# Start-up of the first layer: loading and transposing x in three parts through four PSUM banks, with the first gate product begun between the parts

A Trainium2 kernel in raw Bass, reviewed for correctness before it was run.

## The reference

~~~python
import jax, jax.numpy as jnp
from jax import lax
import numpy as np
D_MODEL = 1024
BATCH = 1
SEQ = 512
DEPTH = 2
CHUNK = 64
LEFT_CHUNKS = 8
BAND = LEFT_CHUNKS + 1
N_HEADS = 16
HEAD_DIM = D_MODEL // N_HEADS
D_ATT = N_HEADS * HEAD_DIM
REL_CLIP = 128
N_REL = 2 * REL_CLIP + 1
D_RNN = ((4 * D_MODEL // 3 + 127) // 128) * 128
RNN_BLOCKS = 16
RNN_BLOCK_DIM = D_RNN // RNN_BLOCKS
CONV_WIDTH = 4
LRU_C = 8.0
D_FF = ((8 * D_MODEL // 3 + 127) // 128) * 128
EPS = 1e-6
IN_SPLITS = (D_RNN, 2 * D_RNN, 2 * D_RNN + D_ATT, 2 * D_RNN + 2 * D_ATT,
             2 * D_RNN + 3 * D_ATT, 2 * D_RNN + 3 * D_ATT + D_MODEL)
D_IN = 2 * D_RNN + 3 * D_ATT + 2 * D_MODEL
kernel_name = "hybrid_rglru_chunkattn_macaron"
def rms_norm(x, g):
    xf = x.astype(jnp.float32)
    ms = jnp.mean(xf * xf, axis=-1, keepdims=True)
    return (xf * lax.rsqrt(ms + EPS) * g.astype(jnp.float32)).astype(x.dtype)
def swiglu(h, w_gate, w_up, w_down):
    return (jax.nn.silu(h @ w_gate) * (h @ w_up)) @ w_down
def causal_depthwise_conv(x, w, b):
    S = x.shape[1]
    xp = jnp.pad(x, ((0, 0), (CONV_WIDTH - 1, 0), (0, 0)))
    out = b
    for j in range(CONV_WIDTH):
        out = out + xp[:, j:j + S] * w[j]
    return out
def block_diag_linear(x, w, b):
    B, S, _ = x.shape
    xb = x.reshape(B, S, RNN_BLOCKS, RNN_BLOCK_DIM)
    return jnp.einsum('bshi,hij->bshj', xb, w).reshape(B, S, D_RNN) + b
def rg_lru(x, w_a, b_a, w_x, b_x, lam):
    r = jax.nn.sigmoid(block_diag_linear(x, w_a, b_a).astype(jnp.float32))
    i = jax.nn.sigmoid(block_diag_linear(x, w_x, b_x).astype(jnp.float32))
    log_a = -LRU_C * r * jax.nn.softplus(-lam.astype(jnp.float32))
    a = jnp.exp(log_a)
    inp = jnp.sqrt(-jnp.expm1(2.0 * log_a)) * (i * x.astype(jnp.float32))
    def combine(left, right):
        a_l, b_l = left
        a_r, b_r = right
        return a_l * a_r, a_r * b_l + b_r
    _, h = lax.associative_scan(combine, (a, inp), axis=1)
    return h.astype(x.dtype)
def rel_bias_index():
    q_pos = np.arange(CHUNK)[:, None]
    k_pos = np.arange(BAND * CHUNK)[None, :] - LEFT_CHUNKS * CHUNK
    return np.clip(q_pos - k_pos, -REL_CLIP, REL_CLIP) + REL_CLIP
def chunked_attention(q, k, v, rel_table):
    B, S, H, Dh = q.shape
    N = S // CHUNK
    qc = q.reshape(B, N, CHUNK, H, Dh)
    pad = ((0, 0), (LEFT_CHUNKS, 0), (0, 0), (0, 0), (0, 0))
    kp = jnp.pad(k.reshape(B, N, CHUNK, H, Dh), pad)
    vp = jnp.pad(v.reshape(B, N, CHUNK, H, Dh), pad)
    band_idx = np.arange(N)[:, None] + np.arange(BAND)[None, :]
    kb = kp[:, band_idx].reshape(B, N, BAND * CHUNK, H, Dh)
    vb = vp[:, band_idx].reshape(B, N, BAND * CHUNK, H, Dh)
    valid = np.repeat(band_idx >= LEFT_CHUNKS, CHUNK, axis=1)
    bias = rel_table.astype(jnp.float32)[:, rel_bias_index()]
    s = jnp.einsum('bnqhd,bnkhd->bhnqk', qc, kb).astype(jnp.float32) * (HEAD_DIM ** -0.5)
    s = s + bias[None, :, None]
    s = jnp.where(valid[None, None, :, None, :], s, -1e30)
    p = jax.nn.softmax(s, axis=-1).astype(v.dtype)
    o = jnp.einsum('bhnqk,bnkhd->bnqhd', p, vb)
    return o.reshape(B, S, H * Dh)
def setup_inputs(seed: int = 0) -> dict:
    key = jax.random.key(seed)
    ks = jax.random.split(key, 32)
    nrm = lambda k, shape, scale: jax.random.normal(k, shape, jnp.float32) * scale
    gain = lambda k, shape: 1.0 + 0.02 * jax.random.normal(k, shape, jnp.float32)
    u = jax.random.uniform(ks[9], (DEPTH, D_RNN), jnp.float32, minval=0.9, maxval=0.999)
    a0 = u ** (1.0 / LRU_C)
    return {
        "x": nrm(ks[0], (BATCH, SEQ, D_MODEL), 1.0),
        "norm_ffn1": gain(ks[1], (DEPTH, D_MODEL)),
        "ffn1_w_gate": nrm(ks[2], (DEPTH, D_MODEL, D_FF), D_MODEL ** -0.5),
        "ffn1_w_up": nrm(ks[3], (DEPTH, D_MODEL, D_FF), D_MODEL ** -0.5),
        "ffn1_w_down": nrm(ks[4], (DEPTH, D_FF, D_MODEL), D_FF ** -0.5),
        "norm_mix": gain(ks[5], (DEPTH, D_MODEL)),
        "w_in": nrm(ks[6], (DEPTH, D_MODEL, D_IN), D_MODEL ** -0.5),
        "gate_bias": nrm(ks[7], (DEPTH, 2 * D_MODEL), 0.01),
        "conv_w": nrm(ks[8], (DEPTH, CONV_WIDTH, D_RNN), CONV_WIDTH ** -0.5),
        "conv_b": nrm(ks[10], (DEPTH, D_RNN), 0.01),
        "rg_w_a": nrm(ks[11], (DEPTH, RNN_BLOCKS, RNN_BLOCK_DIM, RNN_BLOCK_DIM), RNN_BLOCK_DIM ** -0.5),
        "rg_b_a": nrm(ks[12], (DEPTH, D_RNN), 0.01),
        "rg_w_x": nrm(ks[13], (DEPTH, RNN_BLOCKS, RNN_BLOCK_DIM, RNN_BLOCK_DIM), RNN_BLOCK_DIM ** -0.5),
        "rg_b_x": nrm(ks[14], (DEPTH, D_RNN), 0.01),
        "rg_lambda": jnp.log(a0) - jnp.log1p(-a0),
        "w_up_a": nrm(ks[15], (DEPTH, D_RNN, D_MODEL), D_RNN ** -0.5),
        "q_gain": gain(ks[16], (DEPTH, HEAD_DIM)),
        "k_gain": gain(ks[17], (DEPTH, HEAD_DIM)),
        "rel_table": nrm(ks[18], (DEPTH, N_HEADS, N_REL), 0.1),
        "w_up_b": nrm(ks[19], (DEPTH, D_ATT, D_MODEL), D_ATT ** -0.5),
        "w_out": nrm(ks[20], (DEPTH, D_MODEL, D_MODEL), D_MODEL ** -0.5),
        "norm_ffn2": gain(ks[21], (DEPTH, D_MODEL)),
        "ffn2_w_gate": nrm(ks[22], (DEPTH, D_MODEL, D_FF), D_MODEL ** -0.5),
        "ffn2_w_up": nrm(ks[23], (DEPTH, D_MODEL, D_FF), D_MODEL ** -0.5),
        "ffn2_w_down": nrm(ks[24], (DEPTH, D_FF, D_MODEL), D_FF ** -0.5),
    }
def reference(x, norm_ffn1, ffn1_w_gate, ffn1_w_up, ffn1_w_down, norm_mix, w_in, gate_bias,
              conv_w, conv_b, rg_w_a, rg_b_a, rg_w_x, rg_b_x, rg_lambda, w_up_a,
              q_gain, k_gain, rel_table, w_up_b, w_out,
              norm_ffn2, ffn2_w_gate, ffn2_w_up, ffn2_w_down):
    B, S, _ = x.shape
    for l in range(DEPTH):
        x = x + 0.5 * swiglu(rms_norm(x, norm_ffn1[l]), ffn1_w_gate[l], ffn1_w_up[l], ffn1_w_down[l])
        h = rms_norm(x, norm_mix[l])
        proj = h @ w_in[l]
        xr, yr, q, k, v, g_a, g_b = jnp.split(proj, IN_SPLITS, axis=-1)
        hr = rg_lru(causal_depthwise_conv(xr, conv_w[l], conv_b[l]),
                    rg_w_a[l], rg_b_a[l], rg_w_x[l], rg_b_x[l], rg_lambda[l])
        y_a = (jax.nn.gelu(yr) * hr) @ w_up_a[l]
        qh = rms_norm(q.reshape(B, S, N_HEADS, HEAD_DIM), q_gain[l])
        kh = rms_norm(k.reshape(B, S, N_HEADS, HEAD_DIM), k_gain[l])
        vh = v.reshape(B, S, N_HEADS, HEAD_DIM)
        y_b = chunked_attention(qh, kh, vh, rel_table[l]) @ w_up_b[l]
        gates = jnp.concatenate([g_a, g_b], axis=-1) + gate_bias[l]
        gate_a = jax.nn.sigmoid(gates[..., :D_MODEL])
        gate_b = jax.nn.sigmoid(gates[..., D_MODEL:])
        x = x + (gate_a * y_a + gate_b * y_b) @ w_out[l]
        x = x + 0.5 * swiglu(rms_norm(x, norm_ffn2[l]), ffn2_w_gate[l], ffn2_w_up[l], ffn2_w_down[l])
    return x
_drawn_inputs = setup_inputs
def setup_inputs(seed=0):
    import zlib
    import numpy as np
    out = dict(_drawn_inputs(seed))
    spreads = {}
    factors = {'norm_ffn1': 4.392,
     'norm_mix': 5.79,
     'gate_bias': 8.0,
     'rg_b_a': 23.293,
     'rg_b_x': 8.0,
     'q_gain': 8.0,
     'k_gain': 8.0,
     'rel_table': 7.362,
     'norm_ffn2': 4.984,
     'conv_b': 3.129}
    for name, (base, spread) in spreads.items():
        noise = np.random.default_rng([zlib.crc32(name.encode()), seed]).standard_normal(out[name].shape)
        drawn = base * np.exp(spread * noise) if base else spread * noise
        out[name] = __import__('jax').numpy.asarray(drawn.astype(out[name].dtype))
    for name, factor in factors.items():
        out[name] = (out[name] * factor).astype(out[name].dtype)
    return out
~~~

## The kernel before

This version passed the check below.

Parts that the change does not touch are left out, as marked.

~~~python
from contextlib import ExitStack
import numpy as np
import concourse.bass as bass
from concourse import mybir
F32, F32R = mybir.dt.float32, mybir.dt.float32r
ACT, ALU = mybir.ActivationFunctionType, mybir.AluOpType
P = 128
D, S, DEPTH = 1024, 512, 2
HEADS, HD, CHUNK = 16, 64, 64
REL_CLIP, CONV, LRU_C, EPS = 128, 4, 8.0, 1e-6
RNN = ((4 * D // 3 + P - 1) // P) * P
RB = RNN // 16
FF = ((8 * D // 3 + P - 1) // P) * P
KD, KR, KF, KS = D // P, RNN // P, FF // P, S // P
PAIR = 2 * P
TURNS = FF // PAIR
SLOTS, AHEAD = 4, 3
IDLE_TURNS = (16, 4)
CW = 4 * PAIR
XR0, YR0, Q0 = 0, RNN, 2 * RNN
K0, V0, G0 = Q0 + D, Q0 + 2 * D, Q0 + 3 * D
NB = RNN // RB
REST, MAIN = P - RB, KR
GROUPS = [[0, 1], [2, 3, 11], [4, 5, 12], [6, 7, 13], [8, 9, 10, 14, 15]]
GATED = [b for group in GROUPS for b in group]
HELD = 4
ORDER = np.concatenate([np.r_[t * RB:(t + 1) * RB, MAIN * RB + t * REST:MAIN * RB + (t + 1) * REST] for t in range(KR)])
# ... lines 28 to 43 left out
UP_A = [G11A, G11A, G11B, G11B]
XR_CHUNKS = (KR // 2) * len(G8) + 1
FFN_CHUNKS = TURNS * 4 + (KD // 2) * len(G22)
MIX_CHUNKS = 2 * XR_CHUNKS + len(GROUPS) + sum(map(len, UP_A)) + 2 * KD + 2 * KD + KD + KD + KD
CHUNKS = 2 * FFN_CHUNKS + MIX_CHUNKS
BEFORE_ATTENTION = FFN_CHUNKS + MIX_CHUNKS - 3 * KD
PAR, NPAR = {}, 0
for _name, _n in (("ffn1_next", KD), ("mix", KD), ("ffn2", KD), ("gate", 2 * KD), ("conv_w", CONV * KR),
                  ("conv_b", KR), ("b_a", NB), ("b_x", NB), ("lam", KR), ("q_gain", 1), ("k_gain", 1)):
    PAR[_name] = NPAR
    NPAR += _n
RELW = 2 * REL_CLIP + 1
RELPAD = 3 * P - 1
RELROW = 5 * P
SCRATCH = 2048
LINE = 512
SMALL_END = 190
TURNED = [(0, KS * P, (0,)), (KS * P, KS * P, (1, 3)), (2 * KS * P, 2 * P, (2,))]
LATE, EARLY = (2, 3), (1, 0)
ENDS = [(0, KD // 2), (KD // 2, KD - 2), (KD - 2, KD - 1), (KD - 1, KD)]
BANDS_HELD = 3
HALF_LN2 = 0.5 * float(np.log(2.0))
TINY = 1e-37
PER_TURN = {"hi_made": 4, "lo_made": 4, "chunk_begun": 4, "for_dve": 4, "silu_made": 2, "to_split": 2,
            "split_hi": 2, "split_lo": 2,
            **{f"bank_read{b}": 1 for b in range(4)}, **{f"raw_loaded{s}": 16 for s in range(SLOTS)}}
class Count:
    def __init__(self, start):
        self.n, self.loops = start, {}
    def value(self):
        v = self.n
        for reg, per in self.loops.values():
            v = reg * per + v
        return v
# ... lines 78 to 108 left out
def trunk(nc, x_in, w_gate1, w_up1, w_down1, w_in, rg_band, w_up_a, w_up_b, w_out, w_gate2, w_up2, w_down2,
          params, rel_rev, first_gain, out):
    rel_rows = nc.dram_tensor("rel_rows", (DEPTH * HEADS, RELROW), F32)
    rel_band = nc.dram_tensor("rel_band", (DEPTH * HEADS, P, S), F32)
    ctx = ExitStack()
    with ctx:
        def sb(name, shape, dt=F32):
            return ctx.enter_context(nc.sbuf_tensor(name, shape, dt))
        def views(*parts):
            made = []
            with ExitStack() as scope:
                for n, (name, shape, dt) in enumerate(parts):
                    made.append(scope.enter_context(nc.sbuf_tensor(name, shape, dt)))
            return made
        def sem(name):
            return ctx.enter_context(nc.semaphore(name))
# ... lines 125 to 146 left out
        R = KR * S
# ... lines 148 to 158 left out
        TRI, N = P * (KS * (KS + 1) // 2), KD * S
# ... lines 160 to 172 left out
        ps = ctx.enter_context(nc.psum_tensor("ps", [P, 8, S], F32))
# ... lines 174 to 204 left out
            "conv_step": conv_step, "gated": gated, "tanh_made": tanh_made, "logs_made": logs_made,
            "diff_made": diff_made, "drive_made": drive_made, "scan_step": scan_step, "soft_step": soft_step,
            "lam_exp": lam_exp, "decay_made": decay_made, "gelu_made": gelu_made, "qk_made": qk_made,
            "qk_rstd": qk_rstd, "scored": scored, "exp_made": exp_made, "inv_made": inv_made,
            "late_prob": late_prob, "early_prob": early_prob, "heads_out": heads_out,
            "gb_made": gb_made, "gb_act": gb_act, "ga_act": ga_act, "col_turned": col_turned, "xr_scaled": xr_scaled,
            "band_masked": band_masked, "par_loaded": par_loaded,
            **{f"turned{e}": turned[e] for e in range(2)},
            **{f"bank_read{b}": bank_read[b] for b in range(8)},
            **{f"raw_loaded{s}": raw_loaded[s] for s in range(SLOTS)},
            **{f"band_loaded{n}": band_loaded[n] for n in range(BANDS_HELD)}}
        par_free, gain_loaded = sem("par_free"), sem("gain_loaded")
        x_loaded = [sem(f"x_loaded{n}") for n in range(2 * KS)]
        rel_loaded, rel_padded, rel_stored, consts_made = (
            sem("rel_loaded"), sem("rel_padded"), sem("rel_stored"), sem("consts_made"))
        out_made, out_stored = [sem(f"out_made{h}") for h in range(2)], sem("out_stored")
        end_turned = [sem(f"end_turned{h}") for h in range(2)]
        def end_block(n, c):
            if c == 0:
                return ps[:, n * KS // 2:(n + 1) * KS // 2, :]
            a, b = ENDS[c]
            return ps[:, 2 * (c - 1) + n, 0:KS // 2 * (b - a) * P].rearrange("p (t w) -> p t w", t=KS // 2)
        STARTS = {"lo_made": SLOTS}
        def counts(**starts):
            return Counts(counted, {**STARTS, **starts})
        def mix_bank(n):
            return 2 + n % 6
        def in_turn(*order):
            bank, n = {}, 2
            for kind, first, last in order:
                for t in range(first, last):
                    bank[kind, t] = mix_bank(n)
                    n += 1
            return bank
        BANK = in_turn(("xr", 0, 6), ("gate", 0, 4), ("xr", 6, 8), ("gate", 4, 10), ("xr", 8, 10), ("gate", 10, 16),
                       ("xr", 10, 11), ("gate", 16, 22), ("yr", 0, 2), ("gate", 22, 32), ("yr", 2, KR), ("g", 0, KD),
                       ("ua", 0, KD), ("qk", 0, 2 * KD))
        V_BANKS = [4, 5, 2, 3, 6, 4, 5, 7]
        UB_T, OUT_T = 0, KD
        TURN_BANK, OUT_BANK, GB_BANK = ((4, 5), (1, 3), (4, 5)), 6, 7
        def score_at(t, e, i):
            b = {3: 2 * e + 1, 2: 2 * e, 1: TURN_BANK[2][e] if t else 2 * e + 1, 0: 2 * e}[i]
            at = 3 * P if i == 0 and t else 0
            return b, slice(at, at + (i + 1) * P)
        block = ctx.enter_context(nc.Block())
        @block.sync
        def _(sp):
            C = counts(lo_made=0)
            place = [0]
            def load(src, shape, held=P):
                s = place[0] % SLOTS
                place[0] += 1
                sp.wait_ge(lo_made, C.next(lo_made))
                n = int(np.prod(shape))
                dst = raw[0:held, s, 0:n].rearrange("p (a b) -> p a b", a=shape[0])
                sp.dma_start(dst, src).then_inc(raw_loaded[s], 16)
            def rows(w, kt):
                return w.rearrange("l (k p) n -> p (l k) n", p=P)
            def pairs(w, kt, l, col, n_pairs, groups):
                v_ = rows(w, kt)
                for j in range(n_pairs):
                    for a, b in (groups[j] if isinstance(groups[0], list) else groups):
                        load(v_[:, bass.ds(l * kt + a, b - a), col + j * PAIR:col + (j + 1) * PAIR], (b - a, PAIR))
            def ffn(w_gate, w_up, w_down, l, behind_first=None):
                g_, u_ = rows(w_gate, KD), rows(w_up, KD)
                if behind_first:
                    for w in (g_, u_):
                        for a, b in G8:
                            load(w[:, bass.ds(l * KD + a, 4), 0:PAIR], (4, PAIR))
                            if w is g_ and a == 0:
                                behind_first()
                first = 1 if behind_first else 0
                with sp.Fori(first, TURNS) as i:
                    C.enter("turn", PER_TURN, i, first)
                    for w in (g_, u_):
                        for a, b in G8:
                            load(w[:, bass.ds(l * KD + a, 4), bass.ds(i * PAIR, PAIR)], (4, PAIR))
                    C.leave("turn", TURNS)
                pairs(w_down, KF, l, 0, KD // 2, G22)
            def u_moves(l, b):
                slot = (b - MAIN) % HELD
                sp.wait_ge(u_split, l * KR + pieces(b)[-1][0] + 1)
                if b - MAIN >= HELD:
                    sp.wait_ge(for_act, KD + gates_through(l, b - HELD))
                for t, first, last, to in pieces(b):
                    sp.dma_start(block_u[slot][to:to + last - first, :, :].bitcast(F32),
                                 u_parts[first:last, :, t, :].bitcast(F32)).then_inc(u_moved[slot], 16)
            def gates_move(l, b):
                sp.wait_ge(gate_made, gates_through(l, b))
                for t, first, last, to in pieces(b):
                    sp.dma_start(i_and_r[first:last, :, t, :],
                                 block_gates[(b - MAIN) % 2][to:to + last - first, :, :]
                                 ).then_inc(gates_moved[(b - MAIN) % 2], 16)
            def x_in_tiles():
                x_t = x_in.rearrange("b (t p) d -> p (b t) d", p=P)
                for part in range(2):
                    at = slice(part * D // 2, (part + 1) * D // 2)
                    for n in range(KS):
                        sp.dma_start(x_tok[:, n, at], x_t[:, n, at]).then_inc(x_loaded[part * KS + n], 16)
            for l in range(DEPTH):
                final = l == DEPTH - 1
                if l:
                    sp.wait_ge(par_free, l)
                    sp.dma_start(par[:, :].rearrange("p (a n) -> p a n", a=1),
                                 params.rearrange("l p n -> p l n")[:, bass.ds(l, 1), :]).then_inc(par_loaded, 16)
                ffn(w_gate1, w_up1, w_down1, l, None if l else x_in_tiles)
                win = rows(w_in, KD)
                bands = rg_band.rearrange("l p n -> p l n")
                def gate_weights(n):
                    first = 2 * RB * sum(len(group) for group in GROUPS[:n])
                    last = first + 2 * RB * len(GROUPS[n])
# ... lines 316 to 353 left out
                pairs(w_in, KD, l, Q0, KD, G8)
                sp.wait_ge(band_masked, C.next(band_masked))
                sp.wait_ge(rel_stored, 32)
                def band_of(head):
                    n = head % BANDS_HELD
# ... lines 359 to 368 left out
                for t in range(KD + 1):
# ... lines 370 to 373 left out
                    if t >= 2:
                        sp.wait_ge(exp_made, C.next(exp_made, 2 * KS))
                        for head in range(BANDS_HELD + 2 * (t - 2), min(BANDS_HELD + 2 * (t - 1), HEADS)):
                            band_of(head)
# ... lines 378 to 386 left out
            for c, (a, b) in enumerate(ENDS):
                for n in range(2):
                    sp.wait_ge(out_made[n], c + 1)
                    sp.dma_start(out_t[:, n * half:(n + 1) * half, a * P:b * P],
                                 y_tok[:, n * half:(n + 1) * half, a * P:b * P]).then_inc(out_stored, 16)
            sp.wait_ge(out_stored, 2 * len(ENDS) * 16)
        @block.gpsimd
        def _(pool):
            C = counts()
            nc.gpsimd.memset(soft[:, 0, :], 0.0).then_inc(lo_made, SLOTS)
            nc.gpsimd.memset(soft[:, 1, :], 0.0).then_inc(square_used, 2)
            nc.gpsimd.memset(ident[:, :], 0.0).then_inc(consts_made, 1)
            nc.gpsimd.memset(ones[:, :].bitcast(F32), 1.0).then_inc(chunk_begun, AHEAD)
            nc.gpsimd.memset(ones_head[:, :].bitcast(F32), 0.0).then_inc(consts_made, 1)
# ... lines 401 to 419 left out
        def _(act):
            C = counts()
            place = [0]
            def ring(n=1):
                for _ in range(n):
# ... lines 425 to 427 left out
                    act.wait_ge(raw_loaded[s], C.next(raw_loaded[s], 16))
                    nc.scalar.activation(whi[:, s, :], raw[:, s, :], ACT.Copy).then_inc(hi_made, C.made(hi_made))
            def col(name, j=0):
                return par[:, PAR[name] + j:PAR[name] + j + 1]
            def hi_of(dst, src):
                act.wait_ge(to_split, C.next(to_split))
                nc.scalar.activation(dst, src, ACT.Copy).then_inc(split_hi, C.made(split_hi))
            def squared(t, src):
                act.wait_ge(square_used, C.next(square_used))
                nc.scalar.activation(square[:, t % 2, :], src, ACT.Square).then_inc(square_made, C.made(square_made))
            def summed(ahead):
                C.step(square_used, ahead)
                act.wait_ge(square_used, C.now(square_used))
                C.step(square_used, -ahead)
            def sum_high():
                summed(1)
                nc.scalar.activation(square_hi[:, 0, :], square[:, 1, :], ACT.Copy).then_inc(norm_hi, C.made(norm_hi))
            def rstd_from(b, rstd=rstd):
                act.preload_act_table_set("natural_log_exp_and_others")
# ... lines 447 to 450 left out
                nc.scalar.activation(rstd, rstd, ACT.Exp, scale=-0.5).then_inc(rstd_made, C.made(rstd_made))
            def high(t, src, gain):
                nc.scalar.activation(h_hi[:, t, :], src, ACT.Identity, scale=gain).then_inc(split_hi, C.made(split_hi))
            def renewed(t, b, gain):
                C.step(bank_read[b])
                act.wait_ge(bank_read[b], C.now(bank_read[b]))
                high(t, x[:, t, :], gain)
                squared(t, x[:, t, :])
            def ffn(gains, ends=False, first=None, behind=None, ahead=2):
                sum_high()
                ring(ahead)
# ... lines 462 to 482 left out
                    for t in (2 * j, 2 * j + 1):
                        if ends:
                            C.step(bank_read[4 + t % 4])
                        else:
                            renewed(t, 4 + t % 4, gains(t))
            act.preload_act_table_set("natural_log_exp_and_others")
            act.dma_start(next_gain[:, :], first_gain).then_inc(gain_loaded, 16)
            act.dma_start(par[:, :].rearrange("p (a n) -> p a n", a=1),
                          params.rearrange("l p n -> p l n")[:, 0:1, :]).then_inc(par_loaded, 16)
            act.dma_start(rel_t[:, RELPAD:RELPAD + RELW], rel_rev).then_inc(rel_loaded, 16)
            ring()
            act.wait_ge(gain_loaded, 16)
            for t in range(KD):
                act.wait_ge(for_act, C.next(for_act))
                high(t, ps[:, t, :], next_gain[:, t:t + 1])
                if t in (KD - 3, KD - 1):
                    ring()
            for t in range(KD):
                if t < KD // 2:
                    C.step(bank_read[t])
                else:
                    act.wait_ge(split_lo, t + 1)
                    nc.scalar.activation(x[:, t, :], ps[:, t, :], ACT.Copy
                                         ).then_inc(bank_read[t], C.made(bank_read[t]))
            ring()
            for t in range(KD):
                act.wait_ge(bank_read[t], C.now(bank_read[t]))
                C.step(square_used)
                nc.scalar.activation(gb_out[:, t, :], x[:, t, :], ACT.Square).then_inc(square_made, C.made(square_made))
            def bands_made():
                act.wait_ge(rel_padded, 1)
                act.dma_start(rel_rows[:, :], rel_t[:, :]).then_inc(rel_stored, 16)
                act.wait_ge(rel_stored, 16)
                act.dma_start(rel_band[:, :, :], bass.AP(rel_rows, P - 1, [[RELROW, DEPTH * HEADS], [-1, P], [1, S]])
                              ).then_inc(rel_stored, 16)
            for l in range(DEPTH):
                final = l == DEPTH - 1
                C.step(par_loaded, 16)
                def decay_begun():
                    C.step(soft_step, 2)
                    act.wait_ge(soft_step, C.now(soft_step))
                    nc.scalar.activation(soft[:, 1, :], soft[:, 1, :], ACT.Exp, scale=-1.0
# ... lines 525 to 532 left out
                def conv_hi(t):
                    C.step(bank_read[BANK["xr", t]])
                    act.wait_ge(bank_read[BANK["xr", t]], C.now(bank_read[BANK["xr", t]]))
                    nc.scalar.activation(u_hi[:, t, :], u[:, t, :], ACT.Copy).then_inc(split_hi, C.made(split_hi))
                def gates(*blocks):
                    for b in blocks:
                        n = b - MAIN
                        if n >= 0 and (l or n >= 2):
                            act.wait_ge(gates_moved[n % 2], moved(l, b, 2) - 16 * len(pieces(b)))
                        for g in range(2):
                            if n >= 0:
# ... lines 544 to 547 left out
                            nc.scalar.activation(dst, ps[0:RB, BANK["gate", 2 * GATED.index(b) + g], :],
                                                 ACT.Sigmoid, bias=col("b_x" if g else "b_a", b)[0:RB, :]
                                                 ).then_inc(gate_made, C.made(gate_made))
                def decayed(first, last):
                    for m in range(first, last):
                        act.wait_ge(gated, C.next(gated))
# ... lines 554 to 728 left out
        def _(dve):
            C = counts(square_used=2)
            def col(name, j=0):
                return par[:, PAR[name] + j:PAR[name] + j + 1]
            def lo_of(dst, src, hi):
                dve.wait_ge(split_hi, C.next(split_hi))
                nc.vector.tensor_tensor(dst, src, hi.bitcast(F32), ALU.subtract).then_inc(split_lo, C.made(split_lo))
            def added(t):
                dve.wait_ge(square_made, C.next(square_made, 2 if t == 1 else 1))
                if t > 1:
                    dve.wait_ge(square_used, C.now(square_used))
                nc.vector.tensor_tensor(square[:, t % 2, :], square[:, t % 2, :], square[:, (t + 1) % 2, :], ALU.add
                                        ).then_inc(square_used, C.made(square_used))
            def low(t, src, gain):
                dve.wait_ge(split_hi, C.next(split_hi))
                nc.vector.scalar_tensor_tensor(h_lo[:, t, :], src, gain, h_hi[:, t, :].bitcast(F32), ALU.mult,
                                               ALU.subtract).then_inc(split_lo, C.made(split_lo))
            def summed(t):
                if t >= 2:
                    added(t - 1)
# ... lines 749 to 757 left out
            def renewed(t, gain):
# ... lines 759 to 762 left out
                summed(t)
            def ffn(gain, ends=False, behind=None):
                with dve.Fori(0, TURNS) as i:
                    C.enter("turn", PER_TURN, i)
                    for m in range(2):
                        dve.wait_ge(for_dve, C.next(for_dve))
                        nc.vector.tensor_tensor(gate[:, m, :], ps[:, m, :], rstd, ALU.mult
                                                ).then_inc(bank_read[m], C.made(bank_read[m]))
                    for m in range(2):
                        dve.wait_ge(split_lo, C.now(split_lo, 1 - m))
                        dve.wait_ge(for_dve, C.next(for_dve))
                        nc.vector.tensor_tensor(tmp[:, m, :], ps[:, 2 + m, :], rstd, ALU.mult
                                                ).then_inc(bank_read[2 + m], C.made(bank_read[2 + m]))
# ... lines 776 to 787 left out
                for t in range(KD):
                    dve.wait_ge(for_dve, C.next(for_dve))
                    nc.vector.scalar_tensor_tensor(x[:, t, :], ps[:, 4 + t % 4, :], 0.5, x[:, t, :], ALU.mult, ALU.add
                                                   ).then_inc(bank_read[4 + t % 4], C.made(bank_read[4 + t % 4]))
                    if ends:
                        for c in {KD - 3: (0, 1), KD - 1: (2, 3)}.get(t, ()):
                            a, b = ENDS[c]
                            dve.wait_ge(end_turned[1], c + 1)
                            nc.vector.tensor_copy(y_tok[:, KS // 2:KS, a * P:b * P], end_block(1, c)
                                                  ).then_inc(out_made[1], 1)
                    else:
                        dve.wait_ge(bank_read[4 + t % 4], C.now(bank_read[4 + t % 4]))
                        renewed(t, gain)
            dve.wait_ge(gain_loaded, 16)
            def first_x(t):
                nc.vector.tensor_copy(x[:, t, :], ps[:, t, :]).then_inc(bank_read[t], C.made(bank_read[t]))
            for t in range(KD):
                low(t, ps[:, t, :], next_gain[:, t:t + 1])
                for n in {0: (0,), 2: (1,), 5: (2, 3)}.get(t, ()):
                    first_x(n)
            for t in range(KD // 2, KD):
                C.step(bank_read[t])
            dve.wait_ge(square_made, C.next(square_made))
            for t in range(1, KD):
                dve.wait_ge(square_made, C.next(square_made))
                if t > 1:
                    dve.wait_ge(square_used, C.now(square_used))
                nc.vector.tensor_tensor(square[:, 1, :], gb_out[:, 0, :] if t == 1 else square[:, 1, :], gb_out[:, t, :],
                                        ALU.add).then_inc(square_used, C.made(square_used))
            sum_low()
            dve.wait_ge(rel_loaded, 16)
            nc.vector.tensor_copy(rel_t[:, 0:RELPAD],
                                  rel_t[:, RELPAD:RELPAD + 1].to_broadcast([DEPTH * HEADS, RELPAD])
                                  ).then_inc(rel_padded, 1)
            for l in range(DEPTH):
                final = l == DEPTH - 1
                dve.wait_ge(par_loaded, C.next(par_loaded, 16))
                lam = par[:, PAR["lam"]:PAR["lam"] + KR]
                neg, z, c, e = (soft[:, n, :] for n in range(4))
                nc.vector.tensor_scalar(neg, lam, -1.0, None, ALU.mult).then_inc(soft_step, C.made(soft_step))
                dve.wait_ge(soft_step, C.now(soft_step))
# ... lines 829 to 831 left out
                def decays():
                    dve.wait_ge(lam_exp, C.next(lam_exp))
                    nc.vector.tensor_scalar(c, z, 2.0, None, ALU.add).then_inc(soft_step, C.made(soft_step))
                    dve.wait_ge(soft_step, C.now(soft_step))
                    nc.vector.reciprocal(c, c).then_inc(soft_step, C.made(soft_step))
# ... lines 837 to 843 left out
                    for n in range(15, 1, -2):
                        nc.vector.scalar_tensor_tensor(e, e, 1.0 / n, c, ALU.add, ALU.mult
                                                       ).then_inc(soft_step, C.made(soft_step))
                        dve.wait_ge(soft_step, C.now(soft_step))
                    nc.vector.scalar_tensor_tensor(e, e, 1.0, z, ALU.add, ALU.mult).then_inc(soft_step, C.made(soft_step))
                    dve.wait_ge(soft_step, C.now(soft_step))
                    nc.vector.tensor_scalar(neg, neg, 0.0, LRU_C, ALU.max, ALU.mult).then_inc(soft_step, C.made(soft_step))
# ... lines 851 to 862 left out
                def xr_out(b):
                    dve.wait_ge(for_dve, C.next(for_dve))
                    nc.vector.tensor_tensor(ps[:, b, :], ps[:, b, :], rstd_mix[:, :], ALU.mult
                                            ).then_inc(xr_scaled, C.made(xr_scaled))
                def scaled(dst, b):
                    dve.wait_ge(for_dve, C.next(for_dve))
                    nc.vector.tensor_tensor(dst, ps[:, b, :], rstd_mix[:, :], ALU.mult
                                            ).then_inc(bank_read[b], C.made(bank_read[b]))
                def conv(t):
                    b = BANK["xr", t]
                    dve.wait_ge(conv_begun, C.next(conv_begun))
                    for back in range(1, CONV):
# ... lines 875 to 877 left out
                        if back < CONV - 1:
                            ins.then_inc(conv_step, C.made(conv_step))
                            dve.wait_ge(conv_step, C.now(conv_step))
                        else:
                            ins.then_inc(bank_read[b], C.made(bank_read[b]))
                def yr_out(t):
                    scaled(y[:, t, :], BANK["yr", t])
# ... lines 885 to 1062 left out
                for t in range(KD):
                    lo_of(m_lo[:, t, :], tmp[:, t % 2, :], m_hi[:, t, :])
                    if t + 2 < KD:
                        dve.wait_ge(split_lo, C.now(split_lo))
                        merged(t + 2)
                for t in range(KD):
                    b = mix_bank(OUT_T + t)
                    dve.wait_ge(for_dve, C.next(for_dve))
                    nc.vector.tensor_tensor(x[:, t, :], ps[:, b, :], x[:, t, :], ALU.add
                                            ).then_inc(bank_read[b], C.made(bank_read[b]))
# ... lines 1073 to 1080 left out
        def _(pe):
            C = counts(square_used=2)
            place = [0]
            begun = [True]
            def chunk():
                s = place[0] % SLOTS
                place[0] += 1
                pe.wait_ge(lo_made, C.next(lo_made))
                begun[0] = False
                return s
            def product(b, w_hi, w_lo, x_hi, x_lo, start, stop):
                ins = pe.matmul(ps[:, b, :], w_hi, x_lo, start=start, stop=False)
                if not begun[0]:
                    ins.then_inc(chunk_begun, C.made(chunk_begun))
                    begun[0] = True
                pe.matmul(ps[:, b, :], w_hi, x_hi, start=False, stop=False)
                return pe.matmul(ps[:, b, :], w_lo, x_hi, start=False, stop=stop)
            def columns(s, at, m):
                return whi[:, s, at + m * P:at + (m + 1) * P], wlo[:, s, at + m * P:at + (m + 1) * P]
            gate_in = {}
            def bank_free(b):
                pe.wait_ge(bank_read[b], C.now(bank_read[b]))
                if b in gate_in:
                    pe.wait_ge(gate_made, gate_in.pop(b))
            def pair(groups, kt, banks, hi, lo, ready, wait, behind=None):
                for g, (a, z) in enumerate(groups):
                    s = chunk()
                    for m, b in enumerate(banks):
                        if g == 0:
                            bank_free(b)
                        for kk in range(a, z):
                            if wait and m == 0:
                                pe.wait_ge(split_lo, C.next(split_lo))
                            ins = product(b, *columns(s, (kk - a) * PAIR, m), hi[:, kk, :], lo[:, kk, :],
                                          kk == 0, kk == kt - 1)
                        if g == len(groups) - 1:
                            ins.then_inc(ready, C.made(ready))
                            C.step(bank_read[b])
                    if behind:
                        behind(g)
            def single(b, hi, lo, ready):
                s = chunk()
                bank_free(b)
                for kk in range(KD):
                    ins = product(b, *columns(s, kk * P, 0), hi[:, kk, :], lo[:, kk, :], kk == 0, kk == KD - 1)
                ins.then_inc(ready, C.made(ready))
                C.step(bank_read[b])
            def summed(b):
                C.step(square_made, KD)
                C.step(square_used, KD - 1)
# ... lines 1131 to 1133 left out
                pe.matmul(ps[:, b, :], ones[:, :], square_hi[:, 0, :], start=False, stop=True
                          ).then_inc(square_used, C.made(square_used))
                C.step(bank_read[b])
            def end_turn(c):
                a, b = ENDS[c]
                for n in range(2):
                    block_ = end_block(n, c)
                    for t in range(KS // 2):
                        for f in range(a, b):
                            at = (n * KS // 2 + t) * P
                            ins = pe.transpose(block_[:, t, (f - a) * P:(f - a + 1) * P], x[:, f, at:at + P], ident[:, :])
                    ins.then_inc(end_turned[n], 1)
            def ending(g):
                if g == 0:
                    for b in range(KS):
                        pe.wait_ge(bank_read[b], C.now(bank_read[b]))
                    end_turn(0)
                if g == 2:
                    for b in (4, 5):
                        pe.wait_ge(bank_read[b], C.now(bank_read[b]))
                    for n in range(2):
                        pe.wait_ge(out_made[n], 1)
                    end_turn(1)
            def ffn(ends=False):
                C.step(rstd_made)
                pair(G8, KD, (0, 1), h_hi, h_lo, for_dve, True)
                pair(G8, KD, (2, 3), h_hi, h_lo, for_dve, False,
                     lambda g: g == 0 and summed(4))
                with pe.Fori(1, TURNS) as i:
                    C.enter("turn", PER_TURN, i, 1)
                    pair(G8, KD, (0, 1), h_hi, h_lo, for_dve, False)
                    pair(G8, KD, (2, 3), h_hi, h_lo, for_dve, False)
                    C.leave("turn", TURNS)
                for j in range(KD // 2):
                    pair(G22, KF, (4 + 2 * (j % 2), 5 + 2 * (j % 2)), act_hi, act_lo, for_dve, j == 0,
                         ending if ends and j == KD // 2 - 1 else None)
            def turning(times, n):
                for _ in range(times):
                    pe.transpose(ps[:, KD - 1, n * P:(n + 1) * P], ident[:, :], ident[:, :])
            pe.wait_ge(consts_made, 5)
            turning(IDLE_TURNS[0], 0)
            def x_turned(part):
                for n in range(KS):
                    pe.wait_ge(x_loaded[part * KS + n], 16)
                    for t in range(part * KD // 2, (part + 1) * KD // 2):
                        ins = pe.transpose(ps[:, t, n * P:(n + 1) * P], x_tok[:, n, t * P:(t + 1) * P], ident[:, :])
                        if n == KS - 1:
                            ins.then_inc(for_act, C.made(for_act))
                            C.step(bank_read[t])
                    if not part and n < KS - 1:
                        turning(IDLE_TURNS[1], n + 1)
            x_turned(0)
            x_turned(1)
            for l in range(DEPTH):
                final = l == DEPTH - 1
                ffn()
                def norm_behind(g):
                    if g == 1:
                        summed(0)
                def columns_turned(g):
                    if g == 0:
                        pe.wait_ge(rstd_made, C.next(rstd_made))
                        pe.wait_ge(bank_read[1], C.now(bank_read[1]))
                        for n in range(KS):
                            at = slice(n * P, (n + 1) * P)
                            ins = pe.transpose(ps[:, 1, at], rstd_mix[:, at], ident[:, :])
                        ins.then_inc(col_turned, C.made(col_turned))
                        C.step(bank_read[1])
                def xr(t, **how):
# ... lines 1203 to 1205 left out
                def gates(group):
                    s = chunk()
                    for n, b in enumerate(group):
# ... lines 1209 to 1215 left out
                        for g in range(2):
# ... lines 1217 to 1220 left out
                            if not begun[0]:
                                ins.then_inc(chunk_begun, C.made(chunk_begun))
                                begun[0] = True
                            pe.matmul(ps[0:RB, to, :], w_hi, x_hi, start=False, stop=False)
# ... lines 1225 to 1249 left out
                def head_sums(t):
                    for n in (t, t + 1):
# ... lines 1252 to 1255 left out
                        pe.matmul(ps[:, n % 2, :], ones_head[:, :], square_hi[:, n % 2, :], start=False, stop=True
                                  ).then_inc(square_used, C.made(square_used))
                        C.step(bank_read[n % 2])
                for t in range(0, 2 * KD, 2):
# ... lines 1260 to 1262 left out
                def scores(t, blocks):
                    for i in blocks:
# ... lines 1265 to 1268 left out
                        for e in range(2):
                            b, part = score_at(t, e, i)
                            head = slice(e * HD, (e + 1) * HD)
                            pe.matmul(ps[:, b, part], q[head, t, i * P:(i + 1) * P], k[head, t, 0:(i + 1) * P],
                                      start=True, stop=True).then_inc(scored, C.made(scored))
                    for i in blocks:
                        for e in range(2):
                            C.step(bank_read[score_at(t, e, i)[0]])
                for half in range(2):
                    for a in range(0, KD, 2):
                        s = chunk()
                        for t in range(KS):
# ... lines 1281 to 1283 left out
                            for kk in (a, a + 1):
# ... lines 1285 to 1288 left out
                                if not begun[0]:
                                    ins.then_inc(chunk_begun, C.made(chunk_begun))
                                    begun[0] = True
                                pe.matmul(ps[:, b, :], h_hi[:, kk, tok], w, start=False, stop=False)
# ... lines 1293 to 1375 left out
def kernel(**inputs):
# ... lines 1377 to 1402 left out
    args = [nc.dram_tensor(n, v.shape, mybir.dt.from_np(v.dtype), kind="ExternalInput").ap()
            for n, v in arrays.items()]
    args.append(nc.dram_tensor("out", (1, S, D), F32, kind="ExternalOutput").ap())
# ... lines 1406 to 1408 left out
~~~

## The change

The change shortens the start of the kernel. x arrives in three column parts (two, two and four feature tiles) and is transposed through banks 4 to 7 only, so banks 0 to 3 are free for the first gate and up products at once. The tensor engine multiplies the first half of the features for the gate product while the last x part is still loading, then transposes that part into banks 4 to 7 again and finishes the gate and up products. The scalar and vector engines work on the first four tiles (high and low split, copy of x, squares and their sum) before the last four arrive.

~~~diff
--- before.py
+++ after.py
@@ -61,8 +61,9 @@
 TURNED = [(0, KS * P, (0,)), (KS * P, KS * P, (1, 3)), (2 * KS * P, 2 * P, (2,))]
 LATE, EARLY = (2, 3), (1, 0)
 ENDS = [(0, KD // 2), (KD // 2, KD - 2), (KD - 2, KD - 1), (KD - 1, KD)]
 BANDS_HELD = 3
+X_PARTS = [(0, 2), (2, 4), (4, 8)]
 HALF_LN2 = 0.5 * float(np.log(2.0))
 TINY = 1e-37
 PER_TURN = {"hi_made": 4, "lo_made": 4, "chunk_begun": 4, "for_dve": 4, "silu_made": 2, "to_split": 2,
             "split_hi": 2, "split_lo": 2,
@@ -213,9 +214,9 @@
             **{f"bank_read{b}": bank_read[b] for b in range(8)},
             **{f"raw_loaded{s}": raw_loaded[s] for s in range(SLOTS)},
             **{f"band_loaded{n}": band_loaded[n] for n in range(BANDS_HELD)}}
         par_free, gain_loaded = sem("par_free"), sem("gain_loaded")
-        x_loaded = [sem(f"x_loaded{n}") for n in range(2 * KS)]
+        x_loaded = [sem(f"x_loaded{n}") for n in range(2 * len(X_PARTS))]
         rel_loaded, rel_padded, rel_stored, consts_made = (
             sem("rel_loaded"), sem("rel_padded"), sem("rel_stored"), sem("consts_made"))
         out_made, out_stored = [sem(f"out_made{h}") for h in range(2)], sem("out_stored")
         end_turned = [sem(f"end_turned{h}") for h in range(2)]
@@ -240,8 +241,10 @@
                        ("xr", 10, 11), ("gate", 16, 22), ("yr", 0, 2), ("gate", 22, 32), ("yr", 2, KR), ("g", 0, KD),
                        ("ua", 0, KD), ("qk", 0, 2 * KD))
         V_BANKS = [4, 5, 2, 3, 6, 4, 5, 7]
         UB_T, OUT_T = 0, KD
+        def x_bank(t):
+            return KD // 2 + t % (KD // 2)
         TURN_BANK, OUT_BANK, GB_BANK = ((4, 5), (1, 3), (4, 5)), 6, 7
         def score_at(t, e, i):
             b = {3: 2 * e + 1, 2: 2 * e, 1: TURN_BANK[2][e] if t else 2 * e + 1, 0: 2 * e}[i]
             at = 3 * P if i == 0 and t else 0
@@ -267,13 +270,12 @@
                         load(v_[:, bass.ds(l * kt + a, b - a), col + j * PAIR:col + (j + 1) * PAIR], (b - a, PAIR))
             def ffn(w_gate, w_up, w_down, l, behind_first=None):
                 g_, u_ = rows(w_gate, KD), rows(w_up, KD)
                 if behind_first:
-                    for w in (g_, u_):
-                        for a, b in G8:
-                            load(w[:, bass.ds(l * KD + a, 4), 0:PAIR], (4, PAIR))
-                            if w is g_ and a == 0:
-                                behind_first()
+                    for w, (a, b), parts in ((g_, G8[0], (0, 1)), (u_, G8[0], (2,)), (g_, G8[1], ()), (u_, G8[1], ())):
+                        load(w[:, bass.ds(l * KD + a, b - a), 0:PAIR], (b - a, PAIR))
+                        for part in parts:
+                            behind_first(part)
                 first = 1 if behind_first else 0
                 with sp.Fori(first, TURNS) as i:
                     C.enter("turn", PER_TURN, i, first)
                     for w in (g_, u_):
@@ -294,14 +296,14 @@
                 for t, first, last, to in pieces(b):
                     sp.dma_start(i_and_r[first:last, :, t, :],
                                  block_gates[(b - MAIN) % 2][to:to + last - first, :, :]
                                  ).then_inc(gates_moved[(b - MAIN) % 2], 16)
-            def x_in_tiles():
+            def x_in_tiles(part):
                 x_t = x_in.rearrange("b (t p) d -> p (b t) d", p=P)
-                for part in range(2):
-                    at = slice(part * D // 2, (part + 1) * D // 2)
-                    for n in range(KS):
-                        sp.dma_start(x_tok[:, n, at], x_t[:, n, at]).then_inc(x_loaded[part * KS + n], 16)
+                at = slice(X_PARTS[part][0] * P, X_PARTS[part][1] * P)
+                for n in range(2):
+                    toks = slice(n * KS // 2, (n + 1) * KS // 2)
+                    sp.dma_start(x_tok[:, toks, at], x_t[:, toks, at]).then_inc(x_loaded[2 * part + n], 16)
             for l in range(DEPTH):
                 final = l == DEPTH - 1
                 if l:
                     sp.wait_ge(par_free, l)
@@ -491,25 +493,36 @@
                           params.rearrange("l p n -> p l n")[:, 0:1, :]).then_inc(par_loaded, 16)
             act.dma_start(rel_t[:, RELPAD:RELPAD + RELW], rel_rev).then_inc(rel_loaded, 16)
             ring()
             act.wait_ge(gain_loaded, 16)
-            for t in range(KD):
+            def first_high(t):
                 act.wait_ge(for_act, C.next(for_act))
-                high(t, ps[:, t, :], next_gain[:, t:t + 1])
-                if t in (KD - 3, KD - 1):
-                    ring()
-            for t in range(KD):
+                high(t, ps[:, x_bank(t), :], next_gain[:, t:t + 1])
+            def first_x(t):
+                act.wait_ge(split_lo, t + 1)
+                nc.scalar.activation(x[:, t, :], ps[:, x_bank(t), :], ACT.Copy
+                                     ).then_inc(bank_read[x_bank(t)], C.made(bank_read[x_bank(t)]))
+            def first_square(t):
                 if t < KD // 2:
-                    C.step(bank_read[t])
-                else:
-                    act.wait_ge(split_lo, t + 1)
-                    nc.scalar.activation(x[:, t, :], ps[:, t, :], ACT.Copy
-                                         ).then_inc(bank_read[t], C.made(bank_read[t]))
-            ring()
-            for t in range(KD):
-                act.wait_ge(bank_read[t], C.now(bank_read[t]))
+                    C.step(bank_read[x_bank(t)])
+                act.wait_ge(bank_read[x_bank(t)], C.now(bank_read[x_bank(t)]))
                 C.step(square_used)
                 nc.scalar.activation(gb_out[:, t, :], x[:, t, :], ACT.Square).then_inc(square_made, C.made(square_made))
+            for t in range(KD // 2):
+                first_high(t)
+            ring()
+            first_square(0)
+            first_square(1)
+            ring()
+            first_square(2)
+            first_square(3)
+            for t in range(KD // 2, KD):
+                first_high(t)
+            ring()
+            for t in range(KD // 2, KD):
+                first_x(t)
+            for t in range(KD // 2, KD):
+                first_square(t)
             def bands_made():
                 act.wait_ge(rel_padded, 1)
                 act.dma_start(rel_rows[:, :], rel_t[:, :]).then_inc(rel_stored, 16)
                 act.wait_ge(rel_stored, 16)
@@ -798,23 +811,29 @@
                     else:
                         dve.wait_ge(bank_read[4 + t % 4], C.now(bank_read[4 + t % 4]))
                         renewed(t, gain)
             dve.wait_ge(gain_loaded, 16)
+            def first_low(t):
+                low(t, ps[:, x_bank(t), :], next_gain[:, t:t + 1])
             def first_x(t):
-                nc.vector.tensor_copy(x[:, t, :], ps[:, t, :]).then_inc(bank_read[t], C.made(bank_read[t]))
-            for t in range(KD):
-                low(t, ps[:, t, :], next_gain[:, t:t + 1])
-                for n in {0: (0,), 2: (1,), 5: (2, 3)}.get(t, ()):
-                    first_x(n)
+                nc.vector.tensor_copy(x[:, t, :], ps[:, x_bank(t), :]
+                                      ).then_inc(bank_read[x_bank(t)], C.made(bank_read[x_bank(t)]))
+            def squares_added(first, last):
+                for t in range(first, last):
+                    dve.wait_ge(square_made, C.next(square_made, 2 if t == 1 else 1))
+                    if t > 1:
+                        dve.wait_ge(square_used, C.now(square_used))
+                    nc.vector.tensor_tensor(square[:, 1, :], gb_out[:, 0, :] if t == 1 else square[:, 1, :],
+                                            gb_out[:, t, :], ALU.add).then_inc(square_used, C.made(square_used))
+            for t in range(KD // 2):
+                first_low(t)
+            for t in range(KD // 2):
+                first_x(t)
+            squares_added(1, KD // 2)
             for t in range(KD // 2, KD):
-                C.step(bank_read[t])
-            dve.wait_ge(square_made, C.next(square_made))
-            for t in range(1, KD):
-                dve.wait_ge(square_made, C.next(square_made))
-                if t > 1:
-                    dve.wait_ge(square_used, C.now(square_used))
-                nc.vector.tensor_tensor(square[:, 1, :], gb_out[:, 0, :] if t == 1 else square[:, 1, :], gb_out[:, t, :],
-                                        ALU.add).then_inc(square_used, C.made(square_used))
+                first_low(t)
+                C.step(bank_read[x_bank(t)])
+            squares_added(KD // 2, KD)
             sum_low()
             dve.wait_ge(rel_loaded, 16)
             nc.vector.tensor_copy(rel_t[:, 0:RELPAD],
                                   rel_t[:, RELPAD:RELPAD + 1].to_broadcast([DEPTH * HEADS, RELPAD])
@@ -1153,13 +1172,35 @@
                         pe.wait_ge(bank_read[b], C.now(bank_read[b]))
                     for n in range(2):
                         pe.wait_ge(out_made[n], 1)
                     end_turn(1)
-            def ffn(ends=False):
+            def opened(banks, a, z, wait):
+                s = chunk()
+                for m, b in enumerate(banks):
+                    if a == 0:
+                        pe.wait_ge(bank_read[b], C.now(bank_read[b]))
+                    for kk in range(a, z):
+                        if wait and m == 0:
+                            pe.wait_ge(split_lo, C.next(split_lo))
+                        ins = product(b, *columns(s, (kk - a) * PAIR, m), h_hi[:, kk, :], h_lo[:, kk, :],
+                                      kk == 0, kk == KD - 1)
+                    if z == KD:
+                        ins.then_inc(for_dve, C.made(for_dve))
+                        C.step(bank_read[b])
+                    if (m, a, wait) == (0, KD // 2, False):
+                        summed(4)
+            def ffn(ends=False, begins=False):
                 C.step(rstd_made)
-                pair(G8, KD, (0, 1), h_hi, h_lo, for_dve, True)
-                pair(G8, KD, (2, 3), h_hi, h_lo, for_dve, False,
-                     lambda g: g == 0 and summed(4))
+                if begins:
+                    opened((0, 1), *G8[0], True)
+                    x_turned(2)
+                    opened((2, 3), *G8[0], False)
+                    opened((0, 1), *G8[1], True)
+                    opened((2, 3), *G8[1], False)
+                else:
+                    pair(G8, KD, (0, 1), h_hi, h_lo, for_dve, True)
+                    pair(G8, KD, (2, 3), h_hi, h_lo, for_dve, False,
+                         lambda g: g == 0 and summed(4))
                 with pe.Fori(1, TURNS) as i:
                     C.enter("turn", PER_TURN, i, 1)
                     pair(G8, KD, (0, 1), h_hi, h_lo, for_dve, False)
                     pair(G8, KD, (2, 3), h_hi, h_lo, for_dve, False)
@@ -1168,26 +1209,30 @@
                     pair(G22, KF, (4 + 2 * (j % 2), 5 + 2 * (j % 2)), act_hi, act_lo, for_dve, j == 0,
                          ending if ends and j == KD // 2 - 1 else None)
             def turning(times, n):
                 for _ in range(times):
-                    pe.transpose(ps[:, KD - 1, n * P:(n + 1) * P], ident[:, :], ident[:, :])
+                    pe.transpose(ps[:, 0, n * P:(n + 1) * P], ident[:, :], ident[:, :])
             pe.wait_ge(consts_made, 5)
             turning(IDLE_TURNS[0], 0)
             def x_turned(part):
                 for n in range(KS):
-                    pe.wait_ge(x_loaded[part * KS + n], 16)
-                    for t in range(part * KD // 2, (part + 1) * KD // 2):
-                        ins = pe.transpose(ps[:, t, n * P:(n + 1) * P], x_tok[:, n, t * P:(t + 1) * P], ident[:, :])
+                    if n % 2 == 0:
+                        pe.wait_ge(x_loaded[2 * part + n // 2], 16)
+                    for t in range(*X_PARTS[part]):
+                        if n == 0 and t >= KD // 2:
+                            pe.wait_ge(bank_read[x_bank(t)], C.now(bank_read[x_bank(t)]))
+                        ins = pe.transpose(ps[:, x_bank(t), n * P:(n + 1) * P], x_tok[:, n, t * P:(t + 1) * P], ident[:, :])
                         if n == KS - 1:
                             ins.then_inc(for_act, C.made(for_act))
-                            C.step(bank_read[t])
-                    if not part and n < KS - 1:
-                        turning(IDLE_TURNS[1], n + 1)
+                            C.step(bank_read[x_bank(t)])
+                    if not part and n == 1:
+                        turning(IDLE_TURNS[1], 1)
             x_turned(0)
+            turning(IDLE_TURNS[1], 2)
             x_turned(1)
             for l in range(DEPTH):
                 final = l == DEPTH - 1
-                ffn()
+                ffn(begins=l == 0)
                 def norm_behind(g):
                     if g == 1:
                         summed(0)
                 def columns_turned(g):
~~~

## The check

The check is the build for the chip, then a run in the instruction-level simulator with its race detector on. The run must end, and the outputs must be finite and agree with the reference within bounds. The ways it can end:

A. it passes
B. a data race: two accesses to the same memory (SBUF, PSUM or DRAM) that nothing orders, a PSUM bank conflict among them
C. a semaphore race: a wait that different increments can meet, or an increment or clear that is not ordered with a wait and can change what the wait sees
D. deadlock or hang: instructions wait on each other for ever, whether the build finds the cycle, the simulator stops, or the run times out
E. NaN or inf turns up in an output or on the way
F. wrong values: finite, but they differ from the reference by more than the check allows
G. a read of memory that was never written or still holds another tile's data, or an access out of bounds
H. the build refuses the kernel: no space, an operand or instruction that the hardware rules do not allow, or a check of the builder such as low-precision accumulation
I. the chip stops the program with an error

## The review, before the run

**Banks 4–7, used twice.** `x_bank(t)` gives 4..7 for t=0..3 and again for t=4..7.
- First use: ACT `first_high(t)` reads the bank, DVE `first_low(t)` reads it after `split_hi`, then DVE `first_x(t)` reads it and increments `bank_read[x_bank(t)]` to 1.
- Second use: PE waits `C.now(bank_read[x_bank(t)])`, which is 1 after the steps in `x_turned(0)` and `x_turned(1)`. DVE's own `split_hi` wait carries the ACT read, so all three readers are ordered before the write.
- After the second use, ACT `first_x` waits `split_lo >= t+1`, so DVE has finished with the bank. Its increment makes the count 2.
- `summed(4)` is the next writer of bank 4. It needs the sum of all eight squares, so it follows those reads.

**bank_read totals.** Each engine used to leave the start with 1 on all eight banks. Now each should hold 0 on banks 0–3 and 2 on banks 4–7.
- PE steps twice per bank through `x_turned`.
- DVE has `made` for t<4 and `C.step` beside `first_low` for t>=4.
- ACT has `C.step` in `first_square` for t<4 and `made` in `first_x` for t>=4.
- All three agree. PE's first waits on banks 0–3 become `>= 0`, which is trivially met. The per-turn counts are relative, so the shift carries through the loops.

**Chunk order.** SP loads g[0:4], u[0:4], g[4:8], u[4:8]. PE opens (0,1) first half, (2,3) first half, (0,1) second half, (2,3) second half. These match, with four chunks as before. ACT still calls `ring()` four times before `ffn`.

**Deadlock.**
- `chunk_begun` starts at `AHEAD` = 3. If each ring waits for its chunk's count (that code is not shown), the fourth needs PE to have begun chunk 0.
- ACT reaches that ring after `first_high(4..7)`, which waits on `x_turned(2)`, and PE issues that after chunk 0.
- Chunk 0 needs `split_lo` 1..4, which depends only on the first four tiles.
- DVE `squares_added(1, 4)` waits for ACT squares 0..3. Those wait for DVE `first_x(0..3)`, which comes earlier in DVE's program.
- Chunk 3 begins before `summed(4)`, which needs `sum_high` and `sum_low`; neither waits on that PE step. No cycle found.

**Other counts.**
- `square_made`: 2+1+1 then 4 is 8, PE's `KD`.
- `square_used`: 3+4 is 7 adds, matching `KD - 1`. ACT still steps 8.
- `split_lo`: PE waits 1..4, then 5..8.
- `for_act`: 8 increments in t order.
- `x_loaded`: six semaphores, indices 0..5, each meeting one DMA of 16. PE waits at n=0 and n=2 for the two token halves.

**Accumulation.** Banks 0 and 1 stay open across the transposes into 4–7 and the products into 2 and 3. The Trainium skill's page "PSUM — Partial Sum Buffer" says a starting matmul clears written-bits only in its own bank, so the open sums survive. The idle `turning` writes moved to bank 0. The first product there starts with `kk == 0` over all 512 columns, on the same engine.

**Same-engine reads after writes.** `squares_added` waits its own `square_used` for t>1, including at t=4. ACT's squares of tiles 4–7 wait `bank_read` >= 2.

**Least trust.** `first_square(0..3)` now writes `gb_out[:, 0:4, :]` before `x_turned(2)` has read its columns of `x_tok`. Formerly every square came after the last `for_act`, so sharing memory was harmless. Several tensors are overlapping `views`, and those declarations are not shown. If `gb_out` lies over `x_tok`, ACT races with the last x DMAs and PE's reads. `x`, `h_hi` and `h_lo` cannot cover `x_tok`, because the earlier version already wrote them while x was loading. `square` is needed while the FFN activations are live, so it is probably separate. For `gb_out` no visible line shows an overlap, and none rules it out.

Numerics: the same operations, with the squares added in the same order.

Chances: A 70%, B 15%, C 3%, D 5%, E 1%, F 3%, G 1%, H 2%, I 0%.

Forecast: A

## The result

The version passed the check. It also gave the right result on a Trainium2 chip.

## Which parts matter

Each of these was run through the same check:

- the change without its part at lines 271 to 303 (from `for w in (g_, u_):`) of the kernel before: was refused by the build ("IndexError: list index out of range /   line 253, in trunk: @block.sync /   line 313, in _: ffn(w_gate1, w_up1, w_down1, l, None if l else x_in_tiles)")
- the change without its part at lines 495 to 816 (from `for t in range(KD):`) of the kernel before: read memory that it had not written, or went out of bounds ("RuntimeError: Attempt to read data for psum tensor ps (id: 1) accessed memory that's partially uninitialized")

## Why

**Banks 4–7 carry two tiles each.** `x_bank(t)` gives 4..7 for tiles 0–3 and again for tiles 4–7.
- In the first use three reads follow the transposes. ACT's `first_high` reads first. DVE's `low` reads after `split_hi`. DVE's `first_x` reads last and raises `bank_read` to 1.
- PE steps its own count once per bank in `x_turned(0)` and `x_turned(1)`. In `x_turned(2)` it waits `C.now(bank_read[x_bank(t)])`, which is 1, under `if n == 0 and t >= KD // 2`. The overwrite therefore follows all three reads.
- Without that wait, nothing shown would order PE's second write after DVE's copy of the earlier tile (not run).
- ACT and DVE do not read one bank together: `low` waits `split_hi`, and ACT's `first_x` waits `act.wait_ge(split_lo, t + 1)`.

**Counts agree on every engine.** Banks 4–7 end the start-up at 2 and banks 0–3 at 0.
- PE steps twice through `x_turned`.
- DVE makes one and takes one `C.step` beside `first_low`.
- ACT steps in `first_square` for t<4 and makes one in `first_x`.
- ACT takes its steps for tiles 0–3 before its own copies, so `first_square(4)` waits for 2. Dropping DVE's `C.step` would leave its later waits one too low (not run).

**Chunks.** SP loads first halves of gate and up, then second halves. PE's four `opened` calls take them in that order. Keeping the old load order would have fed PE gate's second half as up's first half (not run).

**No cycle is found in the lines shown.**
- PE's program has `opened((0, 1), *G8[0], True)` ahead of `x_turned(2)`. It waits for chunk 0's `lo_made` and for `split_lo` 1..4, neither of which needs the last x part.
- DVE has `squares_added(1, KD // 2)` ahead of `first_low(4)`. It waits for ACT's squares 0–3.
- ACT issues those squares ahead of `first_high(4)`. They wait for DVE's `first_x` of tiles 0–3, earlier in DVE's program.
- ACT's fourth `ring()` stands after `first_high(7)`, by which time PE has already begun chunk 0.

**Open sums.** Banks 0 and 1 are half summed while PE transposes into 4–7 and starts banks 2 and 3. The Trainium skill's page "PSUM — Partial Sum Buffer" says a starting matmul clears written-bits only in its own bank. The idle `turning` writes in bank 0 are replaced by the first product, whose `kk == 0` start covers all 512 columns.

**Runs with a part left out.**
- With the old SP loading, the build raised "IndexError: list index out of range". The old `x_loaded[part * KS + n]` would run up to index 7, and the new list has six entries.
- With the old ACT and DVE start-up, the simulator met a read of `ps` that was "partially uninitialized". The old `high(t, ps[:, t, :], ...)` starts at bank 0, where by then only idle transposes of some column ranges can have written. The message does not name the bank, so this is an inference.

These runs show that the parts depend on each other. They do not test PE's bank wait or the chunk order alone. Whether `gb_out` lies over `x_tok` is not settled by a printed line; the pass under the race detector says only that no unordered access was found. No timing is shown.

## On a chip

This version also gave the right result on a Trainium2 chip, so its correctness there has been seen, though no repeat count is printed. The Trainium skill's page "PSUM — Partial Sum Buffer" says PSUM data persist within a process on a chip, and that two engines on one bank and quadrant at the same time collide: they are not stalled, and an error is raised. A bank mix-up that the simulator stops as an unwritten read could therefore return stale data there, and a missing wait on banks 4–7 would depend on timing.

## The review in hindsight

The forecast was right. The step that decided it was the bank-by-bank trace of 4–7: PE's wait is 1, only DVE's `first_x` can bring it, and DVE's earlier `split_hi` wait carries ACT's read along. The second was the recount of `bank_read` on three engines, which gave 2 on banks 4–7 and 0 on banks 0–3 everywhere.

The largest doubt, `gb_out` over `x_tok`, was well placed. The change does move the first squares ahead of the last x transposes, and the declarations that would settle it are left out. The check found no race there, which fits separate memory but does not prove it.

The review did not remark that `summed(4)` now comes after bank 2's `for_dve` increment, where it used to come before it. That is a small gap; the pass shows it did no harm in this run.

## What to carry to other kernels

When a change makes several tiles share a bank, list every reader of the first tile and check that the writer's wait for the second covers all of them, directly or through a chain. Then recount that semaphore on every engine that keeps its own tally, since steps and increments may sit in different loops. A change of bank or of semaphore layout must reach producers and consumers together: here old loading code overran the shorter semaphore list, and old consumers read PSUM that was partly unwritten.
